# A change to a kernel

A Trainium2 kernel in raw Bass. Each change is traced through the code before it is run; then its result is given, and at the end why.

## The inputs

From the reference program:

~~~python
D_MODEL = 2048
BATCH = 1
SEQ = 256
DEPTH = 1
PLE_DIM = 256
EPS = 1e-6
GM_CHUNK = 128
GM_GROUP_DIM = 128
GM_GROUPS = D_MODEL // 256
GM_WIDTH = GM_GROUPS * GM_GROUP_DIM
DN_HEAD_DIM = 128
DN_HEADS = D_MODEL // DN_HEAD_DIM
DN_WIDTH = DN_HEADS * DN_HEAD_DIM
DN_CONV = 4
DN_CHUNK = 64
D_FF = ((-(-(8 * D_MODEL) // 3) + 255) // 256) * 256
IN_SIZES = (2 * GM_WIDTH, 3 * DN_WIDTH, DN_WIDTH, DN_HEADS, DN_HEADS, 2 * D_MODEL)
IN_WIDTH = sum(IN_SIZES)
IN_SPLIT_POINTS = tuple(int(c) for c in np.cumsum(IN_SIZES)[:-1])
kernel_name = "hybrid_gmlp_gated_deltanet_block"
~~~

The reference program's inputs, by name, type and shape:

~~~text
x: float32 [1, 256, 2048]
p: float32 [1, 1, 256, 256]
norm_mix: float32 [1, 2048]
w_in: float32 [1, 2048, 14368]
gm_v_norm: float32 [1, 1024]
gm_w_s: float32 [1, 8, 128, 128]
gm_b_s: float32 [1, 8, 128]
dn_conv_w: float32 [1, 4, 6144]
dn_a_log: float32 [1, 16]
dn_dt_bias: float32 [1, 16]
dn_out_norm: float32 [1, 128]
w_branch_a: float32 [1, 1024, 2048]
w_branch_b: float32 [1, 2048, 2048]
w_out: float32 [1, 2048, 2048]
norm_ffn: float32 [1, 2048]
w_gate_up: float32 [1, 2048, 11264]
w_down: float32 [1, 5632, 2048]
ple_norm: float32 [1, 2048]
w_ple_gate: float32 [1, 2048, 2048]
w_ple_proj: float32 [1, 256, 2048]
norm_final: float32 [2048]
~~~

## The kernel

This version passes the check below. Parts that the changes do not touch are left out, as marked.

~~~python
import numpy as np
import concourse.bass as bass
from concourse import mybir
F32 = mybir.dt.float32
F32R = mybir.dt.float32r
ACT = mybir.ActivationFunctionType
ALU = mybir.AluOpType
ds = bass.ds
P = 128
SEQ = 256
D = 2048
TILES = SEQ // P
KD = D // P
HEADS = 16
GROUP = 4
NGROUPS = HEADS // GROUP
# ... lines 17 to 21 left out
COLS = 512
# ... lines 23 to 45 left out
def half_of(phase, i, n):
    return H0[phase] + PER[phase] * i + n
def use_of(phase, i, buf, n):
    base, per = U0[phase]
    return base[buf] + per[buf] * i + n
def build(nc, win, wba, wa, wb, wo, wgu, wd, wpg, wpp, xT_d, pT_d, cols_d, hv_d, gmw_d, gmb_d, out_d):
    scratch_m = nc.dram_tensor("inv_in", (8, 4, 32, 32), F32, kind="Internal").ap()
    scratch_x = nc.dram_tensor("inv_out", (8, 4, 8, 4, 32), F32, kind="Internal").ap()
    cursor = [(nc.sbuf_base + 63) // 64 * 64]
    def at(name, shape, dt, offset=None):
        size = int(np.prod(shape[1:])) * 4
        if offset is None:
            offset = cursor[0]
            cursor[0] += (size + 31) // 32 * 32
        return nc.alloc_sbuf_tensor_at(name, shape, dt, offset=offset)
    def sem(name):
        return nc.alloc_semaphore(name)
    raw = at("raw", [P, RING, HALF_K, COLS], F32)
    whi = at("whi", [P, RING, HALF_K, COLS], F32R)
    wlo = at("wlo", [P, RING, HALF_K, COLS], F32R)
    xT = at("xT", [P, KD, SEQ], F32)
    ahi = at("ahi", [P, KD, SEQ], F32R)
    alo = at("alo", [P, KD, SEQ], F32R)
    region = cursor[0]
    cursor[0] += 2 * KF * SEQ * 4
    def shared(name, shape, dt, kib):
        return at(name, shape, dt, offset=region + int(kib * 1024))
    oT = shared("oT", [P, HEADS, SEQ], F32, 0)
    conv = [shared(f"conv_{c}", [P, GROUP, SEQ], F32, 16 + 4 * n) for n, c in enumerate("qkv")]
    kn = shared("kn", [P, GROUP, SEQ], F32, 32)
    vbeta = shared("vbeta", [P, 8, P], F32, 36)
    kbeg = shared("kbeg", [P, GROUP, P], F32, 40)
    ktail = shared("ktail", [P, GROUP, P], F32, 42)
    qdec = shared("qdec", [P, GROUP, P], F32, 44)
    negm = shared("negm", [P, 8, P], F32, 46)
    qkT = shared("qkT", [P, 8, P], F32, 50)
    inv = shared("inv", [P, 8, P], F32, 54)
    invT = shared("invT", [P, 8, P], F32, 58)
    blk_m = shared("blk_m", [P, 32, 32], F32, 62)
    blk_x = shared("blk_x", [P, 32, 8], F32, 66)
    blk_eye = shared("blk_eye", [P, 32, 8], F32, 67)
# ... lines 87 to 92 stand in the diff
    nwT = shared("nwT", [P, GROUP, P], F32, 81)
    state = shared("state", [P, GROUP, P], F32, 83)
    vg = shared("vg", [P, TILES, GM], F32, 16)
    uT = shared("uT", [P, GMT, SEQ], F32, 28)
    gmw = shared("gmw", [P, GMT, P], F32, 62)
    gmb = shared("gmb", [P, GMT, P], F32, 66)
    ytmp = shared("ytmp", [P, GMT, SEQ], F32, 16)
    wba_sb = shared("wba_sb", [P, KD, 48], F32, 62)
    g1 = shared("g1", [48, SEQ], F32, 71)
    g2 = shared("g2", [48, SEQ], F32, 72)
    praw = shared("praw", [P, PLE // P, SEQ], F32, 70)
    mask_m = shared("mask_m", [P, P], F32, 85)
    mask_q = shared("mask_q", [P, P], F32, 85.5)
    bg = shared("bg", [80, SEQ], F32, 86)
    ident = shared("ident", [P, P], F32, 87)
    yahi = shared("yahi", [P, GMT, SEQ], F32R, 72)
    yalo = shared("yalo", [P, GMT, SEQ], F32R, 80)
    ybhi = shared("ybhi", [P, KD, SEQ], F32R, 40)
    yblo = shared("yblo", [P, KD, SEQ], F32R, 56)
    mhi = shared("mhi", [P, KD, SEQ], F32R, 0)
    mlo = shared("mlo", [P, KD, SEQ], F32R, 16)
    fhi = shared("fhi", [P, KF, SEQ], F32R, 0)
    flo = shared("flo", [P, KF, SEQ], F32R, 44)
    pw = shared("pw", [P, KD, SEQ], F32, 0)
    cols = at("cols", [P, NCOL], F32)
    ones = at("ones", [P, P], F32)
    R = at("R", [P, SEQ], F32)
    Rt = at("Rt", [P, SEQ], F32)
    hv = at("hv", [48, 3], F32)
    tok = at("tok", [P, 5, TILES, HEADS], F32)
    selg = at("selg", [48, GROUP], F32)
    length = at("length", [P, 3, 8], F32)
    rcol = at("rcol", [P, TILES], F32)
    vsum = at("vsum", [P, 2, TILES], F32)
    vrms = at("vrms", [P, TILES], F32)
    sqsum = at("sqsum", [P, 2, SEQ], F32)
    t = [at(f"t{n}", [P, GROUP, SEQ], F32) for n in range(3)]
    pre_at = cursor[0]
    pre = at("pre", [P, GROUP, SEQ + 4], F32)
    phi = at("phi", [P, PLE // P, SEQ], F32R, offset=pre_at)
    plo = at("plo", [P, PLE // P, SEQ], F32R, offset=pre_at + 2048)
    acc = [nc.alloc_psum_tensor(f"acc{n}", [P, 2, COLS], F32) for n in range(2)]
    ps = [nc.alloc_psum_tensor(f"ps{n}", [P, 2, COLS], F32) for n in range(2)]
    psf = [x[:].rearrange("p a n -> p (a n)") for x in ps]
    def heads(flat, width):
        return flat.rearrange("p (h n) -> p h n", n=width)
    accv = [heads(a[:].rearrange("p a n -> p (a n)"), SEQ) for a in acc]
    psv = [heads(x, SEQ) for x in psf]
    psq = [heads(x, P) for x in psf]
    raw_in = [sem(f"raw_in{n}") for n in range(RING)]
    hi_done, lo_done, half_used = sem("hi_done"), sem("lo_done"), sem("half_used")
    acc_read = [sem(f"acc_read{n}") for n in range(2)]
    cols_in, x_in, ba_in, gm_in = sem("cols_in"), [sem(f"x_in{n}") for n in range(4)], sem("ba_in"), sem("gm_in")
    pool_step, waits_carried = sem("pool_step"), sem("waits_carried")
    consts_made, wba_scaled = sem("consts_made"), sem("wba_scaled")
    sq_added, sq_summed, mean_inv, r_done = sem("sq_added"), sem("sq_summed"), sem("mean_inv"), sem("r_done")
    x0_gain, x0_sq, x0_hi, x0_lo = sem("x0_gain"), sem("x0_sq"), sem("x0_hi"), sem("x0_lo")
    ba_out, rcol_out, rcol_done = sem("ba_out"), sem("rcol_out"), sem("rcol_done")
    ba_dve, ba_act, tok_T, tok_done = sem("ba_dve"), sem("ba_act"), sem("tok_T"), sem("tok_done")
    tok_eg = sem("tok_eg")
    pre_done, conv_mac, conv_done, conv_silu = sem("pre_done"), sem("conv_mac"), sem("conv_done"), sem("conv_silu")
    convv_silu = sem("convv_silu")
    qk_sq, sel_done, g_out = sem("qk_sq"), sem("sel_done"), sem("g_out")
    qk_len, qk_mean, k_inv, k_rooted, k_diag_done, k_rows_out = (sem("qk_len"), sem("qk_mean"), sem("k_inv"), sem("k_rooted"),
                                                                 sem("k_diag_done"), sem("k_rows_out"))
    k_normed, diff_done, decay_done, qdec_done = sem("k_normed"), sem("diff_done"), sem("decay_done"), sem("qdec_done")
    gram_m_out, gram_q_out, negm_done, qkT_done = sem("gram_m_out"), sem("gram_q_out"), sem("negm_done"), sem("qkT_done")
    kT_out, vT_out, k_scaled, v_scaled = sem("kT_out"), sem("vT_out"), sem("k_scaled"), sem("v_scaled")
    m_stored, m_in, x_inv, x_stored, invT_placed, inv_zero = (sem("m_stored"), sem("m_in"), sem("x_inv"), sem("x_stored"),
                                                           sem("invT_placed"), sem("inv_zero"))
    merge_out, merge_act, merge_dve = sem("merge_out"), sem("merge_act"), sem("merge_dve")
# ... lines 164 to 170 stand in the diff
    z_scaled, z_silu, z_gated, yb_hi, yb_lo = sem("z_scaled"), sem("z_silu"), sem("z_gated"), sem("yb_hi"), sem("yb_lo")
    gate_scaled, gate_sig, mix_prod, mix_hi, mix_lo = sem("gate_scaled"), sem("gate_sig"), sem("mix_prod"), sem("mix_hi"), sem("mix_lo")
    res = [{k: sem(f"{k}{n}") for k in ("x", "sq", "gain", "added", "hi", "lo")} for n in range(2)]
    ff_scaled, ff_silu, ff_gate, ff_prod, ff_hi, ff_lo = (sem("ff_scaled"), sem("ff_silu"), sem("ff_gate"), sem("ff_prod"),
                                                        sem("ff_hi"), sem("ff_lo"))
    p_in, p_hi, p_lo, pw_done = sem("p_in"), sem("p_hi"), sem("p_lo"), sem("pw_done")
    ple_scaled, ple_sig, ple_prod, ple_x, ple_sq, ple_gain = (sem("ple_scaled"), sem("ple_sig"), sem("ple_prod"), sem("ple_x"),
                                                            sem("ple_sq"), sem("ple_gain"))
    out_dve, out_pool, stored = sem("out_dve"), sem("out_pool"), sem("stored")
    def load_half(sp, src, row, h, n):
        if not (isinstance(h, int) and h < RING):
            sp.wait_ge(lo_done, h - RING + 1)
        sp.dma_start(raw[:, n % RING], src[ds(row, P), :].rearrange("p (k n) -> p k n", k=HALF_K)).then_inc(raw_in[n % RING], 16)
    def split_hi(act, phase, i, n):
        h, s = half_of(phase, i, n + LEAD), (n + LEAD) % RING
        if isinstance(h, int) and h >= TOTAL:
            return
        act.wait_ge(raw_in[s], i * (16 * PER[phase] // RING) + 16 * (H0[phase] // RING + (n + LEAD) // RING + 1))
        if not (isinstance(h, int) and h < RING):
            act.wait_ge(half_used, h - RING + 1)
        nc.scalar.activation(whi[:, s], raw[:, s], ACT.Copy).then_inc(hi_done, 1)
    def split_lo(dve, phase, i, n):
        h, s = half_of(phase, i, n + LEAD), (n + LEAD) % RING
        if isinstance(h, int) and h >= TOTAL:
            return
        dve.wait_ge(hi_done, h + 1)
        nc.vector.tensor_tensor(wlo[:, s], raw[:, s], whi[:, s].bitcast(F32), ALU.subtract).then_inc(lo_done, 1)
    def use_half(pe, phase, i, n, buf, first, last, kt0, xhi, xlo, rows=False):
        s = n % RING
        pe.wait_ge(lo_done, half_of(phase, i, n) + 1)
        for kt in range(HALF_K):
            k = kt0 + kt
            begin, end = first and kt == 0, last and kt == HALF_K - 1
            if rows:
                for m in range(TILES):
                    xh, xl = xhi[:, k, m * P:(m + 1) * P], xlo[:, k, m * P:(m + 1) * P]
                    o = acc[buf][:, m]
                    nc.tensor.matmul(o, xh, whi[:, s, kt], start=begin, stop=False, skip_group_check=True)
                    nc.tensor.matmul(o, xh, wlo[:, s, kt], start=False, stop=False, skip_group_check=True)
                    mm = nc.tensor.matmul(o, xl, whi[:, s, kt], start=False, stop=end, skip_group_check=True)
            else:
                for m in range(4):
# ... lines 213 to 216 left out
                    mm = nc.tensor.matmul(o, wl, xhi[:, k], start=False, stop=end, skip_group_check=True)
        mm.then_inc(half_used, 1)
# ... lines 219 to 234 left out
    with nc.Block() as block:
        @block.sync
        def _(sp):
# ... lines 238 to 249 left out
            with sp.Fori(1, NGROUPS) as g:
# ... lines 251 to 290 left out
        def _(pool):
# ... lines 292 to 296 left out
            chain(g.memset(ident[:], 0.0), 1)
            g.affine_select(out=ident[:], in_=ident[:], compare_op=ALU.not_equal, fill=1.0, base=0,
# ... lines 299 to 304 left out
                            pattern=[[1, P]], channel_multiplier=-1).then_inc(consts_made, 1)
            g.memset(bg[:], 0.0).then_inc(consts_made, 1)
            g.memset(pre[:, :, 0:4], 0.0).then_inc(consts_made, 1)
            chain(g.memset(sqsum[:], 0.0), 4)
            g.memset(inv[:], 0.0)
            g.memset(invT[:], 0.0).then_inc(inv_zero, 1)
            g.memset(blk_eye[:], 0.0).then_inc(eye_made, 1)
            pool.wait_ge(eye_made, 1)
            for q in range(4):
                g.memset(blk_eye[32 * q:32 * q + 32].rearrange("p i c -> p (i c)")[:, 8 * q:256:33], 1.0).then_inc(eye_made, 1)
                pool.wait_ge(eye_made, q + 2)
            for q in range(8):
                pool.wait_ge(x0_sq, q + 1)
                g.tensor_tensor(sqsum[:], sqsum[:], piece(t[1], q % 2), ALU.add).then_inc(sq_added, 1)
                pool.wait_ge(sq_added, q + 1)
            pool.wait_ge(cols_in, 16)
            pool.wait_ge(ba_in, 32)
            g.tensor_tensor(wba_sb[:], wba_sb[:], bc(cols[:, C_MIX:C_MIX + KD], 48), ALU.mult).then_inc(wba_scaled, 1)
            INV_STEPS = 63
            def invert(d, v):
                chain(g.tensor_copy(blk_x[:], blk_eye[:]), v + 1)
                pool.wait_ge(m_in, 64 * (d + 1))
                for j in range(31):
                    r, c = 31 - j, j // 4 + 1
                    tmp = blk_t[:, 0:r, 0:c]
                    chain(g.tensor_tensor(tmp, blk_m[:, j + 1:32, j:j + 1].to_broadcast([P, r, c]),
                                          blk_x[:, j:j + 1, 0:c].to_broadcast([P, r, c]), ALU.mult), v + 2 + 2 * j)
                    chain(g.tensor_tensor(blk_x[:, j + 1:32, 0:c], blk_x[:, j + 1:32, 0:c], tmp, ALU.add), v + 3 + 2 * j)
                carry_wait(pool)
                g.tensor_copy(blk_xT[:], blk_x[:].rearrange("p i c -> p c i")).then_inc(x_inv, 1)
                pool.wait_ge(diagT_in, 16 * (d + 1))
                carry_wait(pool)
                for a in range(4):
                    g.tensor_copy(invT[32 * a:32 * a + 32, :, 32 * a:32 * a + 32], diagT[32 * a:32 * a + 32]).then_inc(invT_placed, 1)
                    pool.wait_ge(invT_placed, 4 * d + a + 1)
                    carry_wait(pool)
            v0 = 4
            with pool.Fori(0, NGROUPS) as d:
                invert(d, v0 + d * INV_STEPS)
            v0 += NGROUPS * INV_STEPS
            pool.wait_ge(x_stored, 64 * NGROUPS)
            pool.dma_start(gmw[:], gmw_d).then_inc(gm_in, 16)
            pool.dma_start(gmb[:].rearrange("p g n -> p (g n)"), gmb_d.to_broadcast([P, GM])).then_inc(gm_in, 16)
            pool.wait_ge(merge_out, 4 * NGROUPS - 3)
            pool.dma_start(praw[:], pT_d).then_inc(p_in, 16)
            pool.wait_ge(gm_in, 32)
            g.affine_select(out=gmw[:], in_=gmw[:], compare_op=ALU.is_ge, fill=0.0, base=0,
                            pattern=[[0, GMT], [1, P]], channel_multiplier=-1).then_inc(gm_masked, 1)
            def residual(n):
                s = res[n]
                pool.wait_ge(sq_summed, n + 1)
                g.memset(sqsum[:], 0.0).then_inc(s["added"], 1)
                pool.wait_ge(s["added"], 1)
                with pool.Fori(0, 2) as i:
                    for q in range(4):
                        pool.wait_ge(s["sq"], 4 * i + q + 1)
                        g.tensor_tensor(sqsum[:], sqsum[:], piece(t[1], q % 2), ALU.add).then_inc(s["added"], 1)
                        pool.wait_ge(s["added"], 4 * i + q + 2)
            residual(0)
            with pool.Fori(0, FB) as i:
                for j in range(2):
                    pool.wait_ge(ff_silu, 2 * i + j + 1)
                    g.tensor_tensor(piece(t[1], j), piece(t[0], j), over(R[:], 2), ALU.mult).then_inc(ff_gate, 1)
            residual(1)
            pool.wait_ge(sq_summed, 3)
            chain(g.memset(sqsum[:], 0.0), v0 + 1)
            for b in range(NB):
                for j in range(2 if b < NB - 1 else 0):
                    q = 2 * b + j
                    pool.wait_ge(ple_sig, q + 1)
                    if b == 0:
                        pool.wait_ge(pw_done, NB)
                    g.tensor_tensor(piece(t[0], j), piece(t[0], j), tiles(pw, b, j), ALU.mult).then_inc(ple_prod, 1)
                for j in range(2):
                    q = 2 * b + j
                    pool.wait_ge(ple_sq, q + 1)
                    if b < NB - 1:
                        g.tensor_tensor(sqsum[:], sqsum[:], piece(t[1], j), ALU.add).then_inc(sq_added, 1)
                    g.tensor_tensor(tiles(xT, b, j), tiles(xT, b, j),
                                    bc(cols[:, C_FIN + 4 * b + 2 * j:C_FIN + 4 * b + 2 * j + 2], SEQ), ALU.mult).then_inc(ple_gain, 1)
                    if b < NB - 1:
                        pool.wait_ge(sq_added, 9 + q)
            pool.wait_ge(r_done, 4)
            pool.wait_ge(ple_gain, 8)
            for c in range(6, 8):
                g.tensor_tensor(xT[:, 2 * c:2 * c + 2], xT[:, 2 * c:2 * c + 2], over(R[:], 2), ALU.mult).then_inc(out_pool, 1)
        @block.tensor
        def _(pe):
            mm = nc.tensor.matmul
# ... lines 394 to 399 left out
            def sum_squares(n):
                for k in range(2):
                    last = mm(psf[0][:, 0:SEQ], ones[:], sqsum[:, k], start=(k == 0), stop=(k == 1))
                last.then_inc(sq_summed, 1)
            def beta_a():
                pe.wait_ge(wba_scaled, 1)
                for k in range(KD):
                    last = mm(psf[1][0:48, 0:SEQ], wba_sb[:, k], xT[:, k], start=(k == 0), stop=(k == KD - 1))
                last.then_inc(ba_out, 1)
                pe.wait_ge(r_done, 1)
                for m in range(TILES):
                    last = mm(psf[0][:, COLS + m:COLS + m + 1], R[0:1, m * P:(m + 1) * P], ones[0:1, 0:1], start=True, stop=True)
                last.then_inc(rcol_out, 1)
            def tok_columns():
# ... lines 414 to 416 left out
                for m in range(TILES):
                    last = nc.tensor.transpose(psf[1][:, m * 80:m * 80 + 80], bg[:, m * P:(m + 1) * P], ident[0:80, 0:80])
# ... lines 419 to 428 left out
            def columns(src, n, signal):
                for h in range(GROUP):
                    for m in range(TILES):
                        c = 8 * n + 2 * h + m
                        last = mm(psf[0][:, c:c + 1], tok_tile(src, h, m), ones[:, 0:1], start=True, stop=True)
                last.then_inc(signal, 1)
            def rows(src, signal):
                for b in range(2):
                    last = mm(ps[0][:, b], ones[:], piece(src, b).rearrange("p h n -> p (h n)"), start=True, stop=True)
# ... lines 438 to 448 left out
            def grams(g):
                pe.wait_ge(ps_free, g + 1)
                pe.wait_ge(sel_done, g + 1)
                for h in range(GROUP):
                    last = mm(psv[1][:, h], selg[32:48, h:h + 1].to_broadcast([16, P]), bg[32:48, :], start=True, stop=True)
                last.then_inc(g_out, 1)
                pe.wait_ge(k_normed, g + 1)
                for m in range(TILES):
                    for h in range(GROUP):
                        last = mm(psq[0][:, 4 * m + h], tok_tile(kn, h, m), tok_tile(kn, h, m), start=True, stop=True)
                last.then_inc(gram_m_out, 1)
            def transpose_k(g):
                pe.wait_ge(diff_done, 2 * g + 2)
                for m in range(TILES):
                    for h in range(GROUP):
                        last = nc.tensor.transpose(psq[1][:, 4 * m + h], tok_tile(kn, h, m), ident[:])
                last.then_inc(kT_out, 1)
            def gram_q(g):
                pe.wait_ge(conv_silu, 2 * g + 2)
                pe.wait_ge(k_scaled, 2 * g + 2)
                for m in range(TILES):
                    for h in range(GROUP):
                        last = mm(psq[1][:, 4 * m + h], tok_tile(kn, h, m), tok_tile(conv[0], h, m), start=True, stop=True)
                last.then_inc(gram_q_out, 1)
            def q_gram_columns(g):
                gram_q(g)
                q_columns(g)
            def transpose_v(d):
                pe.wait_ge(convv_silu, d + 1)
                pe.wait_ge(qkT_done, d + 1)
                for m in range(TILES):
                    for h in range(GROUP):
                        last = nc.tensor.transpose(psq[1][:, 4 * m + h], tok_tile(conv[2], h, m), ident[:])
                last.then_inc(vT_out, 1)
            PAIRS = ((0, 32), (64, 96))
            def merge32_a(d):
                pe.wait_ge(diagT_in, 16 * (d + 1))
                pe.wait_ge(qk_mean, 2 * d + 2)
                carry_wait(pe)
                for a, (top, low) in enumerate(PAIRS):
# ... lines 489 to 514 stand in the diff
                last.then_inc(merge_out, 1)
            def merge64_b(d):
                pe.wait_ge(merge_dve, 4 * d + 3)
                carry_wait(pe)
                for x in range(8):
                    last = mm(ps[0][0:64, 1, 64 * x:64 * x + 64], inv[0:64, x, 0:64], p64[:, x], start=True, stop=True)
                last.then_inc(merge_out, 1)
            def first_tile(d):
                pe.wait_ge(merge_dve, 4 * d + 4)
                for h in range(GROUP):
                    last = mm(psq[1][:, h], invT[:, h], vbeta[:, h], start=True, stop=True)
                last.then_inc(delta_out, 1)
                for h in range(GROUP):
                    last = mm(psq[1][:, 4 + h], kbeg[:, h], invT[:, 4 + h], start=True, stop=True)
                last.then_inc(delta_out, 1)
            def carry(d):
                pe.wait_ge(delta_act, 3 * d + 1)
                for h in range(GROUP):
                    last = mm(psq[0][:, h], ktail[:, h], vnew[:, h], start=True, stop=True)
                last.then_inc(delta_out, 1)
            def second_tile(d):
                pe.wait_ge(delta_dve, 2 * d + 2)
                for h in range(GROUP):
                    mm(psq[0][:, 4 + h], invT[:, 4 + h], vbeta[:, 4 + h], start=True, stop=False)
                    last = mm(psq[0][:, 4 + h], nwT[:, h], state[:, h], start=False, stop=True)
                last.then_inc(delta_out, 1)
            def outputs(d):
                pe.wait_ge(delta_act, 3 * d + 2)
                pe.wait_ge(qdec_done, d + 1)
                for h in range(GROUP):
                    mm(psv[1][:, h, 0:P], vnew[:, h], qkT[:, h], start=True, stop=True)
                    mm(psv[1][:, h, P:SEQ], vnew[:, 4 + h], qkT[:, 4 + h], start=True, stop=False)
                    last = mm(psv[1][:, h, P:SEQ], state[:, h], qdec[:, h], start=False, stop=True)
                last.then_inc(delta_out, 1)
            def o_columns(d, g=None):
                pe.wait_ge(delta_act, 3 * d + 3)
                if g is not None:
                    pe.wait_ge(k_normed, g + 1)
                columns(t[2], 2, o_len)
            def o_row(d):
                pe.wait_ge(o_diag, d + 1)
                rows(t[2], o_rows)
            FINISH = {3: transpose_v, 5: merge32_a, 6: merge32_b, 7: merge64_a, 8: merge64_b, 9: first_tile, 10: carry,
                      11: second_tile, 12: outputs}
            START = {15: grams, 18: transpose_k, 22: q_gram_columns}
            def stages(d, g, n0):
# ... lines 561 to 564 left out
                if d is not None:
                    for n, f in FINISH.items():
# ... lines 567 to 585 left out
            with pe.Fori(1, NGROUPS) as g:
                group(g, g - 1)
            def spatial():
                pe.wait_ge(v_normed, TILES)
                pe.wait_ge(gm_masked, 1)
                pe.wait_ge(ps_free, NGROUPS + 1)
                for x in range(GMT):
                    for m in range(TILES):
                        last = mm(psv[x // 4][:, x % 4, m * P:(m + 1) * P], vg[:, m, x * P:(x + 1) * P], gmw[:, x], start=True, stop=True)
                last.then_inc(sv_out, 1)
            for p, buf in ((0, 0), (1, 1)):
                last_steps = {n: (lambda fs: lambda: [f() for f in fs])(fs) for n, fs in stages(NGROUPS - 1, None, p * HID).items()}
# ... lines 598 to 619 left out
                def f():
                    pe.wait_ge(res[n]["added"], 9)
                    sum_squares(n + 1)
# ... lines 623 to 644 left out
            for k in range(2):
                mm(psf[0][:, 0:SEQ], ones[:], sqsum[:, k], start=(k == 0), stop=False)
            for j in range(2):
                pe.wait_ge(ple_sq, 7 + j)
                for k in range(2):
                    last = mm(psf[0][:, 0:SEQ], ones[:], t[1][:, 2 * j + k], start=False, stop=(j == 1 and k == 1))
            last.then_inc(sq_summed, 1)
        @block.scalar
        def _(act):
# ... lines 654 to 659 left out
                f(R[:], Rt[:], ACT.Sqrt).then_inc(r_done, 1)
            def x_hi(c):
                act.wait_ge(x0_gain, c + 1)
                f(ahi[:, 4 * c:4 * c + 4], t[2 * (c % 2)][:], ACT.Copy).then_inc(x0_hi, 1)
            def x_square(q):
                act.wait_ge(x_in[q // 2], 16)
                if q >= 2:
                    act.wait_ge(sq_added, q - 1)
                f(piece(t[1], q % 2), xT[:, 2 * q:2 * q + 2], ACT.Square).then_inc(x0_sq, 1)
            for n in range(-LEAD, 0):
                split_hi(act, "qkv", 0, n)
                c = n + LEAD
                x_hi(n + LEAD)
            x_hi(3)
            x_square(0)
            x_square(1)
            def silu_qk(c, p, g):
                act.wait_ge(conv_done, 12 * g + 4 * (p + 1))
                f(conv[c][:], conv[c][:], ACT.Silu).then_inc(conv_silu, 1)
                act.wait_ge(conv_silu, 2 * g + p + 1)
                f(t[c][:], conv[c][:], ACT.Square).then_inc(qk_sq, 1)
            def silu_k(g):
                silu_qk(1, 0, g)
            def silu_q(g):
                silu_qk(0, 1, g)
            def k_root(d):
                act.wait_ge(k_inv, d + 1)
                f(length[:, 1], length[:, 1], ACT.Sqrt).then_inc(k_rooted, 1)
            def g_exp(d):
                act.wait_ge(g_out, d + 1)
                f(vnew[:, 4:8], psv[1][:, :, P:SEQ], ACT.Exp).then_inc(decay_done, 1)
            def decay_m(d):
                act.wait_ge(diff_done, 2 * d + 1)
                f(negm[:], negm[:], ACT.Exp, scale=-1.0).then_inc(decay_done, 1)
            def decay_q(d):
                act.wait_ge(diff_done, 2 * d + 2)
                f(qkT[:], qkT[:], ACT.Exp).then_inc(decay_done, 1)
            def silu_v(d):
                act.wait_ge(conv_done, 12 * d + 12)
                f(conv[2][:], conv[2][:], ACT.Silu).then_inc(convv_silu, 1)
            def copy_p32(d):
# ... lines 701 to 709 stand in the diff
            def copy_v0(d):
                act.wait_ge(delta_out, 5 * d + 1)
                f(vnew[:, 0:4], psq[1][:, 0:4], ACT.Copy).then_inc(delta_act, 1)
            def copy_v1(d):
                act.wait_ge(delta_out, 5 * d + 4)
                f(vnew[:, 4:8], psq[0][:, 4:8], ACT.Copy).then_inc(delta_act, 1)
            def square_o(d):
                act.wait_ge(delta_out, 5 * d + 5)
                f(t[2][:], psv[1], ACT.Square).then_inc(delta_act, 1)
            def o_rt(d):
                act.wait_ge(o_mean, 2 * d + 2)
                f(length[:, 2], length[:, 2], ACT.Sqrt).then_inc(o_root, 1)
            def store_m(g):
                act.wait_ge(negm_done, g + 1)
                carry_wait(act)
                for a in range(4):
                    act.dma_start(scratch_m[:, a].rearrange("x i j -> i x j"),
                                  negm[32 * a:32 * a + 32, :, 32 * a:32 * a + 32]).then_inc(m_stored, 16)
            def load_m(g):
                act.wait_ge(m_stored, 64 * (g + 1))
                carry_wait(act)
                for q in range(4):
                    act.dma_start(blk_m[32 * q:32 * q + 32].rearrange("p i j -> p (i j)"),
                                  scratch_m.rearrange("x a i j -> (x a) (i j)")).then_inc(m_in, 16)
            def store_x(d):
                act.wait_ge(x_inv, d + 1)
                carry_wait(act)
                for q in range(4):
                    act.dma_start(scratch_x[:, :, :, q].rearrange("x a c i -> (x a) c i"),
                                  blk_xT[32 * q:32 * q + 32]).then_inc(x_stored, 16)
            def load_diag(d):
                act.wait_ge(x_stored, 64 * (d + 1))
                carry_wait(act)
                act.dma_start(diagT[:], scratch_x.rearrange("x a c q i -> (a c q) x i")).then_inc(diagT_in, 16)
            FINISH = {2: (silu_v,), 3: (store_x,), 4: (load_diag,), 6: (copy_p32,), 7: (copy_inv,), 10: (copy_v0,), 12: (copy_v1,),
                      13: (square_o,), 14: (o_rt,)}
            START = {10: (silu_k,), 12: (k_root,), 16: (g_exp, decay_m, decay_q), 17: (store_m,), 18: (load_m,), 21: (silu_q,)}
            def beta_g():
                act.wait_ge(ba_dve, 1)
                f(bg[0:16, :], g1[0:16, :], ACT.Sigmoid).then_inc(ba_act, 1)
                f(hv[32:48, 2:3], hv[32:48, 1:2], ACT.Exp).then_inc(ba_act, 1)
# ... lines 751 to 775 left out
            with act.Fori(1, NGROUPS) as g:
                for n in range(3 * HID):
                    split_hi(act, "qkv", g, n)
                    for stage in FINISH.get(n, ()):
# ... lines 780 to 782 left out
            def v_block(b):
                acc_full(act, "uv", 0, HID * (b + 1))
                if b == 0:
                    act.wait_ge(qdec_done, NGROUPS)
                    act.wait_ge(gram_q_out, NGROUPS)
# ... lines 788 to 798 left out
            def u_block(b):
                act.wait_ge(ps_free, NGROUPS + 1)
# ... lines 801 to 803 left out
            for n in range(4 * HID):
                split_hi(act, "uv", 0, n)
                for stage in FINISH.get(n, ()):
                    stage(NGROUPS - 1)
# ... lines 808 to 814 left out
            for j in range(2):
                act.wait_ge(ya_dve, j + 1)
                f(yahi[:, 4 * j:4 * j + 4], ytmp[:, 4 * j:4 * j + 4], ACT.Copy).then_inc(ya_hi, 1)
            act.wait_ge(p_in, 16)
            f(phi[:], praw[:], ACT.Copy).then_inc(p_hi, 1)
            with act.Fori(0, 2) as i:
                for b in range(2):
# ... lines 822 to 825 left out
                    for j in range(2):
                        act.wait_ge(z_gated, 4 * i + 2 * b + j + 1)
                        f(tiles(ybhi, 2 * i + b, j), piece(t[1], j), ACT.Copy).then_inc(yb_hi, 1)
            with act.Fori(0, NB) as i:
# ... lines 830 to 835 left out
                for j in range(2):
                    act.wait_ge(mix_prod, 6 * i + 5 + j)
                    f(tiles(mhi, i, j), piece(t[2], j), ACT.Copy).then_inc(mix_hi, 1)
            def residual(n, phase, halves):
                s = res[n]
                with act.Fori(0, 2) as i:
                    for b in range(2):
# ... lines 843 to 848 left out
                        for j in range(2):
                            act.wait_ge(s["gain"], 4 * i + 2 * b + j + 1)
                            f(tiles(ahi, 2 * i + b, j), piece(t[0], j), ACT.Copy).then_inc(s["hi"], 1)
            residual(0, "out", HID)
            def ffn(i, first=False):
# ... lines 854 to 861 left out
                for j in range(2):
                    act.wait_ge(ff_prod, 2 * i + j + 1)
                    f(tiles(fhi, i, j), piece(t[2], j), ACT.Copy).then_inc(ff_hi, 1)
# ... lines 865 to 888 left out
        def _(dve):
# ... lines 890 to 937 left out
            def conv_a(c, p):
                return lambda g: convolve(c, p, g, 0)
            def conv_b(c, p):
                return lambda g: convolve(c, p, g, 1)
# ... lines 942 to 950 left out
            def diagonal(c, signal):
                v.tensor_tensor(t[c][:].rearrange("p h (m n) -> p (h m) n", n=P), over(ident[:], 8), bc(length[:, c], P),
# ... lines 953 to 955 left out
                diagonal(1, k_diag_done)
            def norm_k(g):
                dve.wait_ge(k_rows_out, g + 1)
                v.tensor_tensor(kn[:], psv[0], conv[1][:], ALU.mult).then_inc(k_normed, 1)
            def decay_q(g):
                dve.wait_ge(conv_silu, 2 * g + 2)
                v.tensor_tensor(qdec[:], conv[0][:, :, P:SEQ], vnew[:, 4:8, :], ALU.mult).then_inc(qdec_done, 1)
            def token(k, m, h, d):
                return tok[:, k, m, ds(GROUP * d + h, 1)]
            def tokens(k, m, d):
                return bc(tok[:, k, m, ds(GROUP * d, GROUP)], P)
            def diff_m(d):
                dve.wait_ge(decay_done, 3 * d + 1)
                for m in range(TILES):
                    for h in range(GROUP):
                        x = v.scalar_tensor_tensor(negm[:, 4 * m + h], psv[1][:, h, m * P:(m + 1) * P], token(1, m, h, d), mask_m[:],
                                                   ALU.subtract, ALU.max)
                x.then_inc(diff_done, 1)
            def diff_q(d):
                for m in range(TILES):
                    for h in range(GROUP):
                        x = v.scalar_tensor_tensor(qkT[:, 4 * m + h], psv[1][:, h, m * P:(m + 1) * P], token(1, m, h, d), mask_q[:],
                                                   ALU.subtract, ALU.min)
                x.then_inc(diff_done, 1)
            def make_negm(d):
                dve.wait_ge(gram_m_out, d + 1)
                dve.wait_ge(decay_done, 3 * d + 2)
                for m in range(TILES):
                    for h in range(GROUP):
                        x = v.scalar_tensor_tensor(negm[:, 4 * m + h], psq[0][:, 4 * m + h], token(4, m, h, d), negm[:, 4 * m + h],
                                                   ALU.mult, ALU.mult)
                x.then_inc(negm_done, 1)
            def scale_v(d):
                dve.wait_ge(vT_out, d + 1)
                for m in range(TILES):
                    v.tensor_tensor(vbeta[:, 4 * m:4 * m + 4], psq[1][:, 4 * m:4 * m + 4], tokens(0, m, d), ALU.mult).then_inc(v_scaled, 1)
            def scale_k(d):
                dve.wait_ge(kT_out, d + 1)
                v.tensor_tensor(ktail[:], psq[1][:, 0:4], tokens(2, 0, d), ALU.mult).then_inc(k_scaled, 1)
                v.tensor_tensor(kbeg[:], psq[1][:, 4:8], tokens(3, 1, d), ALU.mult).then_inc(k_scaled, 1)
            def make_qkT(d):
# ... lines 997 to 1002 stand in the diff
                    v.tensor_copy(invT[top:top + 32, :, low:low + 32], heads(ps[1][top:top + 32, a, 0:256], 32)).then_inc(merge_dve, 1)
            def copy_p64(d):
                dve.wait_ge(merge_out, 4 * d + 3)
                v.tensor_copy(p64[:], heads(ps[0][0:64, 0], 64)).then_inc(merge_dve, 1)
            def copy_invT64(d):
                dve.wait_ge(merge_out, 4 * d + 4)
                v.tensor_copy(invT[0:64, :, 64:128], heads(ps[0][0:64, 1], 64)).then_inc(merge_dve, 1)
            def copy_nwT(d):
                dve.wait_ge(delta_out, 5 * d + 2)
                v.tensor_scalar(nwT[:], psq[1][:, 4:8], -1.0, None, ALU.mult).then_inc(delta_dve, 1)
            def copy_state(d):
                dve.wait_ge(delta_out, 5 * d + 3)
                v.tensor_copy(state[:], psq[0][:, 0:4]).then_inc(delta_dve, 1)
            def o_inv(d):
                dve.wait_ge(o_len, d + 1)
                v.scalar_tensor_tensor(length[:, 2], psf[0][:, 16:24], 1.0 / P, length[:, 0], ALU.mult, ALU.add).then_inc(o_mean, 1)
                dve.wait_ge(o_mean, 2 * d + 1)
                v.reciprocal(length[:, 2], length[:, 2]).then_inc(o_mean, 1)
                dve.wait_ge(delta_act, 3 * d + 3)
                v.tensor_scalar(oT[:, ds(GROUP * d, GROUP)], psv[1], cols[:, C_DNO:C_DNO + 1], None, ALU.mult).then_inc(o_gained, 1)
            def o_diagonal(d):
                dve.wait_ge(o_root, d + 1)
                diagonal(2, o_diag)
            def norm_o(d):
                dve.wait_ge(o_gained, d + 1)
                dve.wait_ge(o_rows, d + 1)
                o = oT[:, ds(GROUP * d, GROUP)]
# ... lines 1030 to 1036 stand in the diff
            CONV_K = {8: conv_a(1, 0), 9: conv_b(1, 0)}
            def steps(n, d, g):
                if g is not None:
                    for stage in START.get(n, ()):
                        stage(g)
                if d is not None:
                    for stage in FINISH.get(n, ()):
                        stage(d)
                if g is not None and n in CONV_K:
                    CONV_K[n](g)
            def beta_a():
                dve.wait_ge(ba_out, 1)
                v.tensor_tensor(g1[:], psf[1][0:48, 0:SEQ], R[0:48, :], ALU.mult).then_inc(ba_dve, 1)
                dve.wait_ge(ba_dve, 1)
                v.tensor_scalar(g1[32:48, :], g1[32:48, :], hv[32:48, 0:1], None, ALU.add).then_inc(ba_dve, 1)
                dve.wait_ge(ba_dve, 2)
                v.scalar_tensor_tensor(g2[32:48, :], g1[32:48, :], -1.0, g1[32:48, :], ALU.mult, ALU.max).then_inc(ba_dve, 1)
                dve.wait_ge(rcol_out, 1)
                v.tensor_copy(rcol[:], psf[0][:, COLS:COLS + TILES]).then_inc(rcol_done, 1)
            def sum_g():
                dve.wait_ge(ba_act, 4)
                v.scalar_tensor_tensor(g1[32:48, :], g1[32:48, :], 0.0, g2[32:48, :], ALU.max, ALU.add).then_inc(ba_dve, 1)
                dve.wait_ge(ba_dve, 4)
                v.tensor_scalar(g2[32:48, :], g1[32:48, :], hv[32:48, 2:3], -1.0, ALU.mult, ALU.mult).then_inc(ba_dve, 1)
                dve.wait_ge(ba_dve, 5)
                for m in range(TILES):
                    v.tensor_tensor_scan(bg[32:48, m * P:(m + 1) * P], ones[32:48, :], g2[32:48, m * P:(m + 1) * P], 0.0,
                                         ALU.mult, ALU.add).then_inc(ba_dve, 1)
            def tok_copy():
                dve.wait_ge(tok_T, 1)
                src = psf[1][:, 0:160].rearrange("p (m c) -> p m c", m=TILES)
                for k in (1, 0, 2):
                    v.tensor_copy(tok[:, k], src[:, :, 32 * k:32 * k + 16]).then_inc(tok_done, 1)
                dve.wait_ge(tok_done, 3)
                v.tensor_scalar(tok[:, 4], tok[:, 0], -1.0, None, ALU.mult).then_inc(tok_done, 1)
                dve.wait_ge(tok_eg, 1)
                v.tensor_tensor(tok[:, 3], tok[:, 3], tok[:, 0], ALU.mult).then_inc(tok_done, 1)
                dve.wait_ge(tok_done, 5)
                dve.sem_inc(ps_free, 1)
            for n in range(3 * HID):
                split_lo(dve, "qkv", 0, n)
# ... lines 1078 to 1088 left out
            with dve.Fori(1, NGROUPS) as g:
# ... lines 1090 to 1120 left out
            for n in range(4 * HID):
                split_lo(dve, "uv", 0, n)
                steps(n, NGROUPS - 1, None)
# ... lines 1124 to 1280 left out
~~~

## The check

Each version is built for the chip and then run in the instruction-level simulator with its race detector on. The run must end, and the outputs must be finite and agree with the reference within bounds. A version can fail by a data race, a semaphore race, a deadlock, NaN or inf, wrong values, a read of memory that it has not written, or a refusal by the build. The simulator fills memory that was never written with NaN and refuses most reads of bytes that still belong to an earlier tile.

## Change 1, to the kernel above

~~~diff
--- before.py
+++ after.py
@@ -87,6 +87,7 @@
     blk_t = shared("blk_t", [P, 32, 8], F32, 68)
     blk_xT = shared("blk_xT", [P, 8, 32], F32, 69)
     diagT = shared("diagT", [P, 8, 32], F32, 70)
+    diag = shared("diag", [P, 8, 32], F32, 73)
     vnew = shared("vnew", [P, 8, P], F32, 74)
     p32 = shared("p32", [P, 8, 32], F32, 78)
     p64 = shared("p64", [64, 8, 64], F32, 79)
@@ -164,7 +165,7 @@
     delta_out, delta_act, delta_dve = sem("delta_out"), sem("delta_act"), sem("delta_dve")
     o_len, o_mean, o_root, o_diag, o_rows, ps_free = (sem("o_len"), sem("o_mean"), sem("o_root"), sem("o_diag"), sem("o_rows"),
                                                       sem("ps_free"))
-    o_gained, diagT_in, eye_made = sem("o_gained"), sem("diagT_in"), sem("eye_made")
+    o_gained, diagT_in, eye_made, diag_turned = sem("o_gained"), sem("diagT_in"), sem("eye_made"), sem("diag_turned")
     gm_masked, v_gelu, v_mean, v_root, v_normed = sem("gm_masked"), sem("v_gelu"), sem("v_mean"), sem("v_root"), sem("v_normed")
     u_scaled, u_gelu, sv_out, sv_biased, ya_dve, ya_hi, ya_lo = (sem("u_scaled"), sem("u_gelu"), sem("sv_out"), sem("sv_biased"),
                                                                sem("ya_dve"), sem("ya_hi"), sem("ya_lo"))
@@ -489,26 +490,23 @@
                     for x in range(8):
                         last = mm(ps[0][top:top + 32, a, 32 * x:32 * x + 32], negm[low:low + 32, x, top:top + 32],
                                   diagT[low:low + 32, x], start=True, stop=True)
-                for a, bank in ((0, 1), (1, 1), (2, 0)):
-                    part = slice(32 * a, 32 * a + 32)
-                    for x in range(8):
-                        last = mm(ps[0][part, bank, 256 + 32 * x:288 + 32 * x], diagT[part, x], ident[part, part], start=True, stop=True)
                 last.then_inc(merge_out, 1)
             def merge32_b(d):
-                pe.wait_ge(merge_act, 6 * d + 5)
+                pe.wait_ge(merge_act, 5 * d + 2)
+                pe.wait_ge(diag_turned, d + 1)
                 pe.wait_ge(v_scaled, 2 * d + 2)
                 carry_wait(pe)
                 for a, (top, low) in enumerate(PAIRS):
                     for x in range(8):
-                        last = mm(ps[1][top:top + 32, a, 32 * x:32 * x + 32], inv[top:top + 32, x, top:top + 32],
+                        last = mm(ps[1][top:top + 32, a, 32 * x:32 * x + 32], diag[top:top + 32, x],
                                   p32[top:top + 32, x], start=True, stop=True)
                 for x in range(8):
-                    last = mm(ps[1][32:64, 0, 256 + 32 * x:288 + 32 * x], p32[0:32, x], inv[0:32, x, 0:32], start=True, stop=True)
+                    last = mm(ps[1][32:64, 0, 256 + 32 * x:288 + 32 * x], p32[0:32, x], diag[0:32, x], start=True, stop=True)
                 last.then_inc(merge_out, 1)
             def merge64_a(d):
                 pe.wait_ge(invT_placed, 4 * d + 4)
                 pe.wait_ge(merge_dve, 4 * d + 2)
-                pe.wait_ge(merge_act, 6 * d + 6)
+                pe.wait_ge(merge_act, 5 * d + 5)
                 carry_wait(pe)
                 for x in range(8):
                     last = mm(ps[0][0:64, 0, 64 * x:64 * x + 64], negm[64:128, x, 0:64], invT[64:128, x, 64:128], start=True, stop=True)
@@ -701,9 +699,10 @@
                 act.wait_ge(merge_out, 4 * d + 1)
                 for a, top in enumerate((0, 64)):
                     f(p32[top:top + 32], heads(ps[0][top:top + 32, a, 0:256], 32), ACT.Copy).then_inc(merge_act, 1)
-                for a, bank in ((0, 1), (1, 1), (2, 0)):
+                act.wait_ge(diag_turned, d + 1)
+                for a in range(2):
                     part = slice(32 * a, 32 * a + 32)
-                    f(inv[part, :, part], heads(ps[0][part, bank, 256:512], 32), ACT.Copy).then_inc(merge_act, 1)
+                    f(inv[part, :, part], diag[part], ACT.Copy).then_inc(merge_act, 1)
             def copy_inv(d):
                 act.wait_ge(merge_out, 4 * d + 2)
                 f(inv[32:64, :, 0:32], heads(ps[1][32:64, 0, 256:512], 32), ACT.Copy).then_inc(merge_act, 1)
@@ -997,6 +996,9 @@
                 dve.wait_ge(gram_q_out, d + 1)
                 dve.wait_ge(decay_done, 3 * d + 3)
                 v.tensor_tensor(qkT[:], psq[1], qkT[:], ALU.mult).then_inc(qkT_done, 1)
+            def turn_diag(d):
+                dve.wait_ge(diagT_in, 16 * (d + 1))
+                v.transpose(diag[:].rearrange("p x i -> p (x i)"), diagT[:].rearrange("p x i -> p (x i)")).then_inc(diag_turned, 1)
             def copy_invT32(d):
                 dve.wait_ge(merge_out, 4 * d + 2)
                 for a, (top, low) in enumerate(((0, 32), (64, 96))):
@@ -1030,7 +1032,7 @@
                 v.tensor_tensor(o, o, psv[0], ALU.mult).then_inc(ps_free, 1)
             def select_heads(g):
                 v.tensor_copy(selg[32:48, :], ident[32:48, ds(32 + GROUP * g, GROUP)]).then_inc(sel_done, 1)
-            FINISH = {0: (make_qkT, conv_a(2, 2)), 1: (conv_b(2, 2),), 4: (scale_v,), 7: (copy_invT32,), 8: (copy_p64,),
+            FINISH = {0: (make_qkT, conv_a(2, 2)), 1: (conv_b(2, 2),), 4: (scale_v,), 5: (turn_diag,), 7: (copy_invT32,), 8: (copy_p64,),
                       9: (copy_invT64,), 10: (copy_nwT,), 11: (copy_state,), 14: (o_inv, o_diagonal), 15: (norm_o,)}
             START = {11: (select_heads,), 12: (k_mean, k_diag), 13: (norm_k,), 16: (diff_m, diff_q, make_negm),
                      18: (conv_a(0, 1),), 19: (conv_b(0, 1),), 20: (scale_k,), 21: (decay_q,), 23: (q_mean,)}
~~~

### Trace

1. The diff, hunk by hunk.
 - `diag` is added: [P, 8, 32] F32 at region offset 73 KiB, 1 KiB long.
 - Semaphore `diag_turned` is added.
 - PE `merge32_a` loses its 24 identity matmuls into `ps[0]` columns 256 to 511. `merge32_b` waits on `merge_act` 5d+2 and `diag_turned` d+1, and reads `diag` in place of `inv`. `merge64_a` waits on `merge_act` 5d+5.
 - ACT `copy_p32` waits on `diag_turned` and copies two blocks of `diag` into `inv`, where it copied three from PSUM.
 - DVE gains `turn_diag`, which waits on `diagT_in` and transposes `diagT` into `diag`.
 - The DVE `FINISH` table runs `turn_diag` at step 5.

2. Placement of `diag`, bytes 73 to 74 KiB of the region. `g2` holds 72 to 73 (256 fp32 = 1 KiB), `vnew` 74 to 78, `diagT` 70 to 71 and `praw` 70 to 72. Does a live tile cover 73? `yahi` spans 72 to 80, and `flo` covers the range from 44 upward. Both come later: `yahi` is written behind `ya_dve`, in the same late phase that reuses `vnew` and `p32`. `spatial` needs `ps_free` at NGROUPS + 1, which is reached by `norm_o` of the last group, and `yahi` comes from the product that follows. ACT's own reads in `copy_p32` are covered by `merge_act` 5d+5, which PE's `merge64_a` waits for, and that wait and PE's reads of `diag` precede the delta steps that `norm_o` depends on. No growth of SBUF results, since the region already exists. The placement closes.

3. Legality and values of the transpose. Operands are SBUF to SBUF, 128 partitions by 256 fp32, both dimensions multiples of 32. The Trainium skill says a VectorE transpose works on independent 32×32 blocks. Hence `diag[32a+r, x, c]` = `diagT[32a+c, x, r]`, which is what `mm(..., diagT[part, x], ident[part, part])` produced: lhsT transposed times identity. For a = 0 and 1 ACT then fills `inv[part, :, part]` with the same values. The a = 2 block of `inv` was read only as `inv[top:top + 32, x, top:top + 32]` with top = 64 in `merge32_b`; that read now takes `diag[64:96, x]`. `merge64_b` reads only `inv[0:64, x, 0:64]`. Every new read of `diag` falls in bytes that `turn_diag` wrote in full. Values agree.

4. Counts of `merge_act`. Per group: 2 from `p32`, 2 from `inv`, 1 from `copy_inv`, so 5. At d = 0: `p32` done at 2, blocks at 4, `copy_inv` at 5. `merge32_b` waits for 2 and `merge64_a` for 5. At d = 1: 7 and 10. At d = 3: 17 and 20, and the total is 20. All increments come from ACT's one queue. `merge_out` stays at 4 per group, because the last 32-wide matmul of the PAIRS loop now carries the increment. Counts close.

5. Could a cycle form? DVE step 5 waits on `diagT_in`, loaded by ACT at step 4 (`load_diag`) behind `x_stored`, itself from ACT step 3 and Pool's inversion. The Pool chain waits on `m_in`, begun at step 18 of the group before. ACT's `copy_p32` at step 6 waits for DVE step 5, and PE's `merge32_b` at step 6 for both. Nothing on DVE up to step 5 needs ACT step 6 or PE step 6: `scale_v` at step 4 needs `vT_out`, from PE step 3. The waits run forward only.

6. Reuse of `diag` between groups. `turn_diag(1)` overwrites what `merge32_b(0)` and `copy_p32(0)` read. Before it, DVE ran `copy_invT32(0)`, which waited for `merge_out` at 2 (PE's reads done), and `copy_p64(0)`, which waited for 3. `merge64_a(0)` raises 3 only after `merge_act` 5, which lies behind ACT's reads. Ordered.

7. Reuse of `diagT` between groups. `load_diag(d + 1)` must follow `turn_diag(d)`'s read. It waits for `x_stored`, from `x_inv`, from Pool's `invert`, from `m_in`, from `m_stored`, from `store_m`, which waits on `negm_done`. DVE raises that at step 16 of the loop trip, behind its step 5 in that trip. For d = 0, 1 and 2 the chain runs through DVE and closes.

8. After the last group no such trip exists. Who writes bytes 70 to 72 next? Pool: `pool.wait_ge(merge_out, 4 * NGROUPS - 3)` then `pool.dma_start(praw[:], pT_d).then_inc(p_in, 16)`. `praw` is 2 × 256 × 4 = 2048 bytes from 70 KiB, so its first KiB is exactly `diagT`. The threshold is 13, the increment of `merge32_a(3)` (4·3 + 1). Formerly `diagT` was read by PE within `merge32_a` and by Pool itself in `invert`, so 13 released both readers. Now DVE's `turn_diag(3)` reads it too.

9. Does 13 imply that `turn_diag(3)` is finished? `merge32_a(3)` waits on `diagT_in` 64 and `qk_mean` 8. The latter comes from DVE `q_mean` at step 23 of the last loop trip, before `turn_diag(3)` in DVE order. Earlier on PE, `transpose_v(3)` waits for `qkT_done` 4, raised at DVE step 0. The `diag_turned` wait stands in `merge32_b`, which raises 14, not 13.

10. Could PE's weight stream supply the order? `use_half` waits for `lo_done` at `half_of(phase, i, n) + 1`, and DVE's `split_lo` at step n produces half n + LEAD. ACT's prologue calls `x_hi(n + LEAD)` for n from −LEAD to −1, followed by `x_hi(3)`, which points to LEAD = 3. PE at step 5 thus needs only halves that DVE split before its step 5. The exact body of `stages` is left out, yet `5: merge32_a` shows the step, and neither function body holds a wait for DVE step 5.

11. Could another Pool wait do it? Ahead of the `praw` load Pool waits on `diagT_in`, `invT_placed` (its own) and `x_stored` 256. The last comes from ACT's step 3, and `diagT_in` from ACT's step 4. None descends from DVE's step 5. `gm_in` and `gm_masked` follow the load. A schedule where DVE is held at step 4 while PE finishes `merge32_a(3)` lets the DMA overwrite `diagT` under the transpose; the accesses are unordered even if DVE usually wins.

12. PSUM: the removed matmuls vacate `ps[0]` columns 256 to 511, and the ACT reads of them go too. The remaining `p32` reads still follow `merge_out` 4d+1. No new bank access appears.

13. Weighing. Values, counts, the cycle check, `diag` reuse and inter-group `diagT` reuse close. The one open place is the `praw` DMA write against `turn_diag(3)`'s read of `diagT`: the Pool wait for 13 no longer covers every reader. A race detector working on ordering reports it; the doubt left is an order hidden in unprinted lines. The forecast is a data race in SBUF, with the rest of the change sound.

Verdict before the run: it fails with a data race (chance of passing: 10 in 100).

### Result

The version failed with a data race.

~~~text
RaceCondition: Single-core race (core 0)
WRITE(praw_88) without proper synchronization with prior op READ(diagT_73) which is DVE instruction #513, but this WRITE is only synchronized with DVE instructions through #507. The current op is SDMA packets on SWDGE queue 0 (qPoolDynamic) engines 0,1,2,3,4,5,6,7,8,9,10,11,12,13,14,15 (#2 on engine 0).
Prior Instruction I-13959 : DVE StreamTranspose wait:S[diagT_in]>=64 out=[dt.float32@diag_74_set:[[256, 128], [1, 256]]] in=[dt.float32@diagT_73_set:[[256, 128], [1, 256]]]  update:S[diag_turned]++1
Current Instruction I-2615 :  PL DMACopy wait:S[merge_out]>=13 out=[dt.float32@praw_88_set:[[512, 128], [1, 512]]] in=[dt.float32@in_pT_set:[[512, 128], [1, 512]]] queue=qPoolDynamic mode=Copy oob_is_err=True cce_op=AluOpType.bypass single_packet=False ant_dge_precooked=False  update:S[p_in]+=16
~~~

## Trying a fix

Steps 8 and 9 found it. The message's WRITE(praw_88) is Pool's `praw` load behind `merge_out` 13; its READ(diagT_73), DVE #513, is `turn_diag(3)` behind `diagT_in` 64. The load is ordered after DVE only through #507, so its wait must cover the new reader.

~~~diff
--- before.py
+++ after.py
@@ -347,5 +347,5 @@
             pool.dma_start(gmw[:], gmw_d).then_inc(gm_in, 16)
             pool.dma_start(gmb[:].rearrange("p g n -> p (g n)"), gmb_d.to_broadcast([P, GM])).then_inc(gm_in, 16)
-            pool.wait_ge(merge_out, 4 * NGROUPS - 3)
+            pool.wait_ge(merge_out, 4 * NGROUPS - 2)
             pool.dma_start(praw[:], pT_d).then_inc(p_in, 16)
             pool.wait_ge(gm_in, 32)
~~~

The load now waits for 14, raised by `merge32_b(3)`, which waits on `diag_turned` 4 and follows `merge32_a(3)` on PE; both outside readers of `diagT` are covered. Later increments of `merge_out` come from the same queue, so the count is safe. Nothing printed up to `merge32_b(3)` needs Pool's later work: `gm_masked` and `p_in` are used afterwards, so no cycle appears. Left-out lines and a second hidden fault leave a modest doubt. Chance of passing: 90 in 100.

The patched version passed the check.

The run confirms that the threshold 14 orders the `praw` load behind `turn_diag(3)` in the simulator; the patched version was not run on a chip. The patch cures the fault and adds more order than needed: the load now also waits for the 24 matmuls of `merge32_b(3)` and for its waits on `merge_act` and `v_scaled`, so its possible overlap with them is given up. All of change 1 stays.

## Why change 1 failed

The deciding rule comes from the message and the code: an overwrite must be ordered after every reader. Before the change, PE's last reads of `diagT` stood in `merge32_a`, and Pool waited for its own copies through `invT_placed`. The Trainium skill's big-picture page calls unsynchronised access to the same memory a real hazard, so a chip could turn `praw` data into `diag` if the DMA landed first. That harm was not run.

The trace in hindsight. Step 8 decided the case, by noticing that `praw` overlays `diagT` and that the old threshold does not cover the new DVE reader. Its words that 13 released both former readers are false for Pool: `merge32_a` does not wait for Pool's copies, and the load follows them through Pool's own wait on `invT_placed`. Step 9 held as well, and its remark that `merge32_b` waits on `diag_turned` and raises the next count is what the repair uses.

Step 9 also rested on the left-out body of `q_mean` for who raises `qk_mean`, and step 10 on the left-out body of `stages`. The first result settles the doubt that mattered: no hidden wait ordered the DMA behind `turn_diag(3)`. The patched version leaves the counts, the placement of `diag` and the waits in steps 2 to 7 as they were, so in the simulator those closings held.

To carry over. When a change gives a buffer a new or later reader, find the next writer of the same bytes under any name, including after the last loop trip, and check that the write is ordered, directly or through a chain of waits, after that reader's completion.
